# A change to a kernel

A Trainium2 kernel in raw Bass. Each change is traced through the code before it is run; then its result is given, and at the end why.

## The inputs

From the reference program:

~~~python
D_MODEL = 1024
BATCH = 1
SEQ = 2048
DEPTH = 1
D_LRU = D_MODEL // 2
D_CM = D_MODEL - D_LRU
D_MIX = D_LRU + D_CM
LRU_HEADS = 8
LRU_HEAD_DIM = D_LRU // LRU_HEADS
CM_GROUPS = 8
CONV_SHORT = 4
CONV_LONG = 31
LRU_C = 8.0
D_FF = ((8 * D_MODEL + 3 * 256 - 1) // (3 * 256)) * 256
D_IN = 2 * D_LRU + 2 * D_CM
EPS = 1e-6
kernel_name = "hymba_style_rglru_conformer_hybrid"
_drawn_inputs = setup_inputs
def setup_inputs(seed: int = 0) -> dict:
    key = jax.random.key(seed)
    ks = jax.random.split(key, 24)
    f32 = jnp.float32
    def nrm(k, shape, fan_in, scale=1.0):
        return jax.random.normal(k, shape, f32) * (scale * fan_in ** -0.5)
    def gain(k, shape):
        return 1.0 + 0.05 * jax.random.normal(k, shape, f32)
    def bias(k, shape):
        return 0.02 * jax.random.normal(k, shape, f32)
    u = jax.random.uniform(ks[9], (DEPTH, D_LRU), f32, 0.9, 0.999)
    a0 = u ** (1.0 / LRU_C)
    lru_lambda = jnp.log(a0) - jnp.log1p(-a0)
    return {
        "x": jax.random.normal(ks[0], (BATCH, SEQ, D_MODEL), f32),
        "norm_mix": gain(ks[1], (DEPTH, D_MODEL)),
        "w_in": nrm(ks[2], (DEPTH, D_MODEL, D_IN), D_MODEL),
        "conv4_w": nrm(ks[3], (DEPTH, CONV_SHORT, D_LRU), CONV_SHORT),
        "conv4_b": bias(ks[4], (DEPTH, D_LRU)),
        "gate_a_w": nrm(ks[5], (DEPTH, LRU_HEADS, LRU_HEAD_DIM, LRU_HEAD_DIM), LRU_HEAD_DIM),
        "gate_a_b": bias(ks[6], (DEPTH, D_LRU)),
        "gate_x_w": nrm(ks[7], (DEPTH, LRU_HEADS, LRU_HEAD_DIM, LRU_HEAD_DIM), LRU_HEAD_DIM),
        "gate_x_b": bias(ks[8], (DEPTH, D_LRU)),
        "lru_lambda": lru_lambda,
        "dw31_w": nrm(ks[10], (DEPTH, CONV_LONG, D_CM), CONV_LONG),
        "dw31_b": bias(ks[11], (DEPTH, D_CM)),
        "cm_ln_g": gain(ks[12], (DEPTH, D_CM)),
        "cm_ln_b": bias(ks[13], (DEPTH, D_CM)),
        "out_norm_lru": gain(ks[14], (DEPTH, D_LRU)),
        "out_norm_cm": gain(ks[15], (DEPTH, D_CM)),
        "w_out": nrm(ks[16], (DEPTH, D_MIX, D_MODEL), D_MIX, 0.5),
        "norm_ffn": gain(ks[17], (DEPTH, D_MODEL)),
        "w_gate": nrm(ks[18], (DEPTH, D_MODEL, D_FF), D_MODEL),
        "w_up": nrm(ks[19], (DEPTH, D_MODEL, D_FF), D_MODEL),
        "w_down": nrm(ks[20], (DEPTH, D_FF, D_MODEL), D_FF, 0.5),
        "norm_final": gain(ks[21], (D_MODEL,)),
    }
def setup_inputs(seed=0):
    import zlib
    import numpy as np
    out = dict(_drawn_inputs(seed))
    spreads = {}
    factors = {'gate_a_b': 8.0,
     'gate_x_b': 8.0,
     'dw31_b': 4.316,
     'cm_ln_g': 2.988,
     'cm_ln_b': 8.0,
     'out_norm_lru': 4.092,
     'out_norm_cm': 3.473,
     'norm_ffn': 3.088}
    for name, (base, spread) in spreads.items():
        noise = np.random.default_rng([zlib.crc32(name.encode()), seed]).standard_normal(out[name].shape)
        drawn = base * np.exp(spread * noise) if base else spread * noise
        out[name] = __import__('jax').numpy.asarray(drawn.astype(out[name].dtype))
    for name, factor in factors.items():
        out[name] = (out[name] * factor).astype(out[name].dtype)
    return out
~~~

## The kernel

This version passes the check below. Parts that the changes do not touch are left out, as marked.

~~~python
from contextlib import ExitStack
import concourse.bass as bass
from concourse import mybir
ALU = mybir.AluOpType
ACT = mybir.ActivationFunctionType
F32 = mybir.dt.float32
F32R = mybir.dt.float32r
BF16 = mybir.dt.bfloat16
P = 128
TILE = 512
KIB = 1024
EPS = 1e-6
LRU_C = 8.0
SCRATCH = 1024
def hybrid_block(nc, x, norm_mix, w_in, conv4_w, conv4_b, gate_a_w, gate_a_b, gate_x_w, gate_x_b,
                 lru_lambda, dw31_w, dw31_b, cm_ln_g, cm_ln_b, out_norm_lru, out_norm_cm,
                 w_out, norm_ffn, w_gate, w_up, w_down, norm_final, out):
    S, D = x.shape[1], x.shape[2]
    CH = conv4_b.shape[1]
    NJ = CH // P
    KD = D // P
# ... lines 22 to 24 left out
    NH = S // HALF
    NS = HALF // TILE
    NT = S // P
    TPH = HALF // P
    UNITS = NH * NJ
    PPAIRS = 2 * UNITS
    FI = F // P // 2
# ... lines 32 to 46 left out
    NR = R_ONC + 1
# ... lines 48 to 52 left out
    with ExitStack() as ctx:
        base = (nc.sbuf_base + 63) // 64 * 64
        def at(name, shape, dt, offset):
            return nc.alloc_sbuf_tensor_at(name, shape, dt, offset=base + offset)
        def sem(name):
            return ctx.enter_context(nc.semaphore(name))
# ... lines 59 to 62 left out
        wf_hi = [at(f"wf_hi{s}", [P, 2, KD, P], F32R, 16 * s * KIB) for s in range(2)]
        wf_lo = [at(f"wf_lo{s}", [P, 2, KD, P], F32R, (8 + 16 * s) * KIB) for s in range(2)]
# ... lines 65 to 68 left out
        w_hi = [at(f"w_hi{s}", [P, 2, KD, P], F32R, (64 + 16 * s) * KIB) for s in range(2)]
        w_lo = [at(f"w_lo{s}", [P, 2, KD, P], F32R, (72 + 16 * s) * KIB) for s in range(2)]
# ... lines 71 to 76 left out
        h2_hi = at("h2_hi", [P, KD, HALF], F32R, 64 * KIB)
        h2_lo = at("h2_lo", [P, KD, HALF], F32R, 96 * KIB)
        w_raw = [at(f"w_raw{s}", [P, 2, KD, P], F32, (128 + 8 * s) * KIB) for s in range(2)]
        t_hi = [at(f"t_hi{s}", [P, KD, P], F32R, (128 + 8 * s) * KIB) for s in range(2)]
        t_lo = [at(f"t_lo{s}", [P, KD, P], F32R, (132 + 8 * s) * KIB) for s in range(2)]
        uw = at("uw", [P, HALF], F32, 144 * KIB)
        su = at("su", [P, HALF], F32, 148 * KIB)
        ib = at("ib", [P, HALF], F32, 152 * KIB)
        sg = at("sg", [P, HALF], F32, 156 * KIB)
        dst = [at(f"dst{s}", [P, HALF], F32, (160 + 4 * s) * KIB) for s in range(2)]
        y_raw = [at(f"y_raw{n}", [P, KD, P], F32, o * KIB) for n, o in enumerate((90, 104, 144, 148))]
        y_hi = [at(f"y_hi{n}", [P, KD, P], F32R, o * KIB) for n, o in enumerate((112, 120, 152, 160))]
        y_lo = [at(f"y_lo{n}", [P, KD, P], F32R, o * KIB) for n, o in enumerate((116, 124, 156, 164))]
        wd_raw = at("wd_raw", [P, 2, D], F32, 144 * KIB)
        act_gate = [at(f"act_gate{n}", [P, TILE], F32, (152 + 2 * n) * KIB) for n in range(4)]
        xt = [at(f"xt{s}", [P, D], F32, (168 + 4 * s) * KIB) for s in range(3)]
        gw_raw = at("gw_raw", [P, NJ, 2, P], F32, 180 * KIB)
        acc2 = at("acc2", [P, HALF], F32, 180 * KIB)
        xl = at("xl", [P, HALF + 32], F32, 184 * KIB)
        glu = [at(f"glu{s}", [P, HALF + 32], F32, 184 * KIB + 4224 * (1 + s)) for s in range(2)]
        x2 = at("x2", [P, TPH, D], F32, 168 * KIB)
        nd = [at(f"nd{m}", [P, NJ, TILE], F32, o * KIB) for m, o in enumerate((168, 64, 144, 64))]
        nrs = [at(f"nrs{m}", [P, TILE], F32, o * KIB) for m, o in enumerate((176, 88, 94, 88))]
        ny = [at(f"ny{m}", [P, NJ, TILE], F32, o * KIB) for m, o in enumerate((200, 72, 152, 72))]
        nsq = [at(f"nsq{m}", [P, NJ, TILE], F32, o * KIB) for m, o in enumerate((208, 80, 160, 80))]
# ... lines 102 to 112 left out
        mean_w = small("mean_w", P)
# ... lines 114 to 119 left out
        rms = small("rms", 2 * NT)
# ... lines 121 to 130 left out
        ps = [ctx.enter_context(nc.psum_tensor(f"ps{b}", [P, TILE], F32)) for b in range(4)]
        acc = ctx.enter_context(nc.psum_tensor("acc", [P, HALF], F32))
        ps += [acc[:, 0:TILE], acc[:, TILE:HALF]]
        ps += [ctx.enter_context(nc.psum_tensor(f"ps{b}", [P, TILE], F32)) for b in (6, 7)]
        ps = [b[:, :] for b in ps]
# ... lines 136 to 152 left out
        s_aux_done = [sem(f"aux_done{b}") for b in range(2)]
# ... lines 154 to 179 left out
        s_yst = [sem(f"y_stored{s}") for s in range(2)]
        s_nld = [sem(f"norm_loaded{m}") for m in range(S // TILE)]
        s_fold = sem("chunks_summed")
        s_mean = sem("mean_done")
        s_dc = sem("centred")
        s_sq = sem("squares_ready")
        s_var = sem("var_done")
        s_nstd = sem("ln_std")
        s_dn = sem("ln_scaled")
        s_ysw = sem("swish_done")
        s_sq2 = sem("squares2_ready")
        s_sqy = sem("squares_lru_ready")
        s_rm1 = sem("rms_cm_done")
        s_rm2 = sem("rms_lru_done")
        s_rsty = sem("rms_lru_read")
        s_rsts = sem("rms_cm_read")
        s_rms = sem("rms_ready")
        s_yswst = [sem(f"swish_stored{m}") for m in range(S // TILE)]
# ... lines 198 to 200 left out
        s_out = [sem(f"out_bank_done{b}") for b in range(4)]
        s_outf = [sem(f"out_bank_read{b}") for b in range(4)]
        s_xr = [sem(f"residual_loaded{n}") for n in range(4)]
# ... lines 204 to 222 left out
        N0 = NJ + 1
        LEAD = 3
        even, odd = list(range(0, TAPS31, 2)), list(range(1, TAPS31, 2))
        TAP_ORDER = even[:LEAD]
# ... lines 227 to 233 stand in the diff
        TURN_FIRST = {(1, 0, 0): 0, (1, 0, 4): 1, (1, 1, 0): 2, (1, 1, 4): 3}
        GATES_REST = (0, 0, 5)
        NORM_BETWEEN = (1, 1, 2)
        TURN_LAST = {(0, 0, 0): NT - 2, (0, 0, 7): NT - 1}
        TURN_REST = {(0, 0, 1): 4, (0, 0, 5): 5, (0, 1, 1): 6, (0, 1, 5): 7}
        def aux_x(g):
# ... lines 240 to 246 stand in the diff
        def yb(w):
            return w % 2 + 2 * (w // TPH)
        AUX_USES = NT + NS * UNITS
        def turned(w):
            if w < TPH:
                return t_hi[w % 2], t_lo[w % 2], slice(0, P)
            return h2_hi, h2_lo, slice((w - TPH) * P, (w - TPH + 1) * P)
# ... lines 254 to 257 left out
        def _(sp_):
# ... lines 259 to 268 left out
            def load_x(g):
                if g >= 3:
                    sp_.wait_ge(s_aux_done[1], aux_x(g - 3) + 1)
                sp_.dma_start(xt[g % 3][:, :], xr[g]).then_inc(s_x[g % 3], 16)
            def store_unit(u):
# ... lines 274 to 277 left out
                sp_.dma_start(y_scr[j, :, h * HALF:(h + 1) * HALF], gel[u % 2][:, :]).then_inc(s_yst[u % 2], 16)
# ... lines 279 to 297 left out
            def load_norm(m):
                cols = slice(m * TILE, (m + 1) * TILE)
                sp_.dma_start(nd[m][:, :, :], d_scr[:, :, cols].rearrange("j p s -> p j s")).then_inc(s_nld[m], 16)
                sp_.dma_start(ny[m][:, :, :], y_scr[:, :, cols].rearrange("j p s -> p j s")).then_inc(s_nld[m], 16)
            def store_swish(m):
                cols = slice(m * TILE, (m + 1) * TILE)
                sp_.wait_ge(s_ysw, NJ * (m + 1))
                sp_.dma_start(d_scr[:, :, cols].rearrange("j p s -> p j s"), nd[m][:, :, :]).then_inc(s_yswst[m], 16)
            def units_stored(n):
                for s in range(2):
                    sp_.wait_ge(s_dst[s], 16 * n // 2)
                    sp_.wait_ge(s_yst[s], 16 * n // 2)
# ... lines 310 to 320 left out
            def load_y(w):
                if w >= 2:
                    sp_.wait_ge(s_ylo, w - 1)
                cols = slice(w * P, (w + 1) * P)
                sp_.dma_start(y_raw[yb(w)][:, 0:NJ], y_scr[:, :, cols].rearrange("j p s -> p j s")).then_inc(s_yl[w % 2], 16)
                sp_.dma_start(y_raw[yb(w)][:, NJ:KD], d_scr[:, :, cols].rearrange("j p s -> p j s")).then_inc(s_yl[w % 2], 16)
            def load_residual(w):
                i = w % TPH
                if w >= 4:
                    sp_.wait_ge(s_outf[0], w - 3)
                if w >= TPH:
                    sp_.wait_ge(s_x2st[i % 2], 16 * (i // 2 + 1))
                sp_.dma_start(x2[:, i], xr[w]).then_inc(s_xr[w % 4], 16)
            def store_h2(w):
                cols = slice(w * P, (w + 1) * P)
                sp_.wait_ge(s_hn, w + 1)
                sp_.dma_start(x2_scr[w], x2[:, w]).then_inc(s_x2st[w % 2], 16)
                sp_.wait_ge(s_h2lo, 2 * (w + 1))
                sp_.dma_start(hhi_scr[:, :, cols], f32(t_hi[w % 2][:, :, :])).then_inc(s_h2st[w % 2], 16)
                sp_.dma_start(hlo_scr[:, :, cols], f32(t_lo[w % 2][:, :, :])).then_inc(s_h2st[w % 2], 16)
            load_raw(2)
            load_raw(3)
            for u in range(UNITS):
# ... lines 344 to 364 left out
                if u == NJ:
                    units_stored(NJ)
                    sp_.wait_ge(s_aux_done[1], aux_x(NT - 1) + 1)
                    load_norm(0)
            sp_.wait_ge(s_rm2, 1)
            sp_.dma_start(g_row[:, :], norm_ffn.broadcast_to([P, D])).then_inc(s_gmix, 16)
            sp_.dma_start(gfin[:, :], norm_final.rearrange("(a d) -> a d", a=1).broadcast_to([P, D])
                          ).then_inc(s_gfin, 16)
            load_y(1)
            for w in range(3):
                load_residual(w)
            load_y(2)
            load_y(3)
            store_unit(UNITS - 1)
            load_residual(3)
            units_stored(UNITS)
# ... lines 381 to 383 left out
            for w in range(NT):
                for m, first in NORM_STEP.items():
                    if w == first + 4:
                        store_swish(m)
                        sp_.wait_ge(s_yswst[m], 16)
                        sp_.wait_ge(s_rm2, m + 1)
                        sp_.wait_ge(s_rm1, m + 1)
                if 2 <= w < NT - 2:
                    load_y(w + 2)
                if w == 3:
                    sp_.wait_ge(s_rm2, 2)
                    sp_.wait_ge(s_rm1, 2)
# ... lines 396 to 410 left out
            for h in range(NH):
# ... lines 412 to 423 left out
                if h + 1 < NH:
                    for st in range(NS):
                        cols = slice(st * TILE, (st + 1) * TILE)
                        sp_.wait_ge(s_pair[2 * st + 1], PPAIRS + 2 * FI * (h + 1))
                        sp_.dma_start(f32(h2_hi[:, :, cols]), hhi_scr[:, :, cols]).then_inc(s_h2ld[st], 16)
                        sp_.dma_start(f32(h2_lo[:, :, cols]), hlo_scr[:, :, cols]).then_inc(s_h2ld[st], 16)
                for i in range(TPH):
# ... lines 431 to 433 left out
                    if h + 1 < NH:
                        sp_.dma_start(x2[:, i], x2_scr[i]).then_inc(s_x2ld, 16)
# ... lines 436 to 438 left out
        def _(pool):
# ... lines 440 to 456 left out
            def output(u):
                pool.wait_ge(s_h, u + 1)
                g.tensor_tensor(gel[u % 2][:, :], gel[u % 2][:, :], cv[u % 2][:, :], ALU.mult).then_inc(s_fin, 1)
            split_lo(0)
            split_lo(1)
            def gated(u):
                h, j = divmod(u, NJ)
                s = u % 2
                for st in range(NS):
# ... lines 466 to 468 left out
                    g.tensor_tensor(t, t, sg[:, st * TILE:(st + 1) * TILE], ALU.mult).then_inc(s_glu, 1)
# ... lines 470 to 476 left out
            def gated_input(u):
                pool.wait_ge(s_ir, NS * (u + 1))
                pool.wait_ge(s_clo, u + 1)
                g.tensor_tensor(cv[u % 2][:, :], cv[u % 2][:, :], ib[:, :], ALU.mult).then_inc(s_ic, 1)
            def decay(u):
                pool.wait_ge(s_te, 2 * (u + 1))
                g.tensor_tensor(uw[:, :], uw[:, :], one[:, 0:1].broadcast_to([P, HALF]), ALU.add).then_inc(s_p, 1)
                pool.wait_ge(s_p, 2 * u + 1)
                g.tensor_tensor(uw[:, :], uw[:, :], su[:, :], ALU.mult).then_inc(s_p, 1)
# ... lines 486 to 488 left out
                g.tensor_tensor(su[:, :], su[:, :], uw[:, :], ALU.mult).then_inc(s_q, 1)
            def scan_input(u):
                pool.wait_ge(s_root, u + 1)
                pool.wait_ge(s_ic, u + 1)
                g.tensor_tensor(su[:, :], su[:, :], cv[u % 2][:, :], ALU.mult).then_inc(s_sic, 1)
            def complete_d(u):
                pool.wait_ge(s_dcopy, u + 1)
                g.tensor_tensor(dst[u % 2][:, :], dst[u % 2][:, :], acc2[:, :], ALU.add).then_inc(s_dadd, 1)
            def fold(m, what):
                into = ny[m] if what == "lru" else nsq[m]
                source = nd[m] if what == "mean" else into
                pool.wait_ge(*{"mean": (s_nld[m], 32), "lru": (s_sqy, m + 1), "var": (s_sq, m + 1),
                               "cm": (s_sq2, m + 1)}[what])
                g.tensor_tensor(into[:, 0:2], source[:, 0:2], source[:, 2:4], ALU.add).then_inc(s_fold, 1)
                pool.wait_ge(s_fold, folded(m, what) - 1)
                g.tensor_tensor(into[:, 0], into[:, 0], into[:, 1], ALU.add).then_inc(s_fold, 1)
            gated(0)
            for u in range(UNITS):
# ... lines 507 to 512 left out
                    decay(u - 1)
                    scan_input(u - 1)
                if u == N0:
                    fold(0, "mean")
# ... lines 517 to 524 stand in the diff
                g.tensor_tensor(c_lo[:, :], cv[u % 2][:, :], f32(c_hi[:, :]), ALU.subtract).then_inc(s_clo, 1)
                if u >= 1:
                    output(u - 1)
                if u + 1 < UNITS:
                    gated(u + 1)
            def y_lo_part(w):
# ... lines 531 to 544 stand in the diff
            fold(1, "cm")
            for w in range(3, NT):
                y_lo_part(w)
                for m, first in NORM_STEP.items():
                    if w - first == 1:
                        fold(m, "mean")
                    if w - first == 2:
                        fold(m, "var")
                        fold(m, "lru")
                    if w - first == 4:
                        fold(m, "cm")
# ... lines 556 to 571 left out
        def _(act):
# ... lines 573 to 587 left out
            def x_hi(g):
                i = g % TPH
                for b in range(2):
                    act.wait_ge(s_aux_done[b], aux_x(g) + 1)
# ... lines 592 to 595 left out
                    a.copy(h_hi[:, 4 * b:4 * b + 4, i * P:(i + 1) * P],
                           ps[6 + b].rearrange("p (k s) -> p k s", k=4)).then_inc(s_hhi, 1)
# ... lines 598 to 602 left out
            def squares_lru(m):
                act.wait_ge(s_nld[m], 32)
                a.activation(ny[m][:, :, :], ny[m][:, :, :], ACT.Square).then_inc(s_sqy, 1)
            def squares_cm(m):
                act.wait_ge(s_dc, m + 1)
                a.activation(nsq[m][:, :, :], nd[m][:, :, :], ACT.Square).then_inc(s_sq, 1)
            def norm_std(m, bank):
                act.wait_ge(s_var, m + 1)
                a.activation(nrs[m][:, :], ps[bank], ACT.Sqrt, bias=eps[:, 0:1]).then_inc(s_nstd, 1)
            def norm_rms_lru(m, bank):
                act.wait_ge(s_rm2, m + 1)
                a.activation(rms[:, 8 * m:8 * m + 8:2], ps[bank][:, 0:4], ACT.Sqrt, bias=eps[:, 0:1]).then_inc(s_rsty, 1)
            def norm_rms_cm(m, bank):
                act.wait_ge(s_rm1, m + 1)
                a.activation(rms[:, 8 * m + 1:8 * m + 8:2], ps[bank][:, 0:4], ACT.Sqrt, bias=eps[:, 0:1]).then_inc(s_rsts, 1)
            def norm_swish(m):
# ... lines 619 to 623 left out
                a.activation(nsq[m][:, :, :], nd[m][:, :, :], ACT.Square).then_inc(s_sq2, 1)
            def evacuate(u, st, first):
                s = u % 2
                cols = slice(st * TILE, (st + 1) * TILE)
                done = 2 * u + (1 if first else 2)
                act.wait_ge(s_pair[2 * st], done)
                if first:
# ... lines 631 to 633 left out
                    a.copy(glu[s][:, PAD31 + st * TILE:PAD31 + (st + 1) * TILE], ps[2 * st]).then_inc(s_free[2 * st], 1)
                else:
                    if st == 0 and u >= 1:
                        act.wait_ge(s_conv4, u)
                    a.copy(xl[:, PAD4 + st * TILE:PAD4 + (st + 1) * TILE], ps[2 * st]).then_inc(s_free[2 * st], 1)
                act.wait_ge(s_pair[2 * st + 1], done)
                if first:
                    if u >= 1:
                        act.wait_ge(s_glu, (NS + 1) * (u - 1) + st + 1)
                    a.activation(sg[:, cols], ps[2 * st + 1], ACT.Sigmoid).then_inc(s_free[2 * st + 1], 1)
                else:
                    if st == 0 and u >= 2:
                        act.wait_ge(s_yst[s], 16 * (u // 2))
                    a.activation(gel[s][:, cols], ps[2 * st + 1], ACT.Gelu_apprx_tanh).then_inc(s_free[2 * st + 1], 1)
# ... lines 648 to 659 left out
            def gates(u):
                j = u % NJ
                for st in range(NS):
                    cols = slice(st * TILE, (st + 1) * TILE)
                    act.wait_ge(s_aux_done[0], aux_g(u, st) + 1)
                    if st == 0 and u >= 1:
                        act.wait_ge(s_h, u)
                    a.activation(uw[:, cols], ps[6], ACT.Sigmoid, bias=col(j, R_BA)).then_inc(s_rr, 1)
                    act.wait_ge(s_aux_done[1], aux_g(u, st) + 1)
                    if st == 0 and u >= 1:
                        act.wait_ge(s_ic, u)
                    a.activation(ib[:, cols], ps[7], ACT.Sigmoid, bias=col(j, R_BX)).then_inc(s_ir, 1)
                act.wait_ge(s_rr, NS * (u + 1))
                if u == 0:
                    act.wait_ge(s_rate, 3)
                a.activation(su[:, :], uw[:, :], ACT.Tanh, scale=rate[:, j:j + 1]).then_inc(s_te, 1)
                a.activation(uw[:, :], uw[:, :], ACT.Exp, scale=rate2[:, j:j + 1]).then_inc(s_te, 1)
            def root(u):
                act.wait_ge(s_q, 2 * (u + 1))
                a.activation(su[:, :], su[:, :], ACT.Sqrt, scale=-1.0).then_inc(s_root, 1)
                a.activation(uw[:, :], uw[:, :], ACT.Identity, scale=-1.0, bias=1.0).then_inc(s_a, 1)
            def c_split(u):
                act.wait_ge(s_conv4, u + 1)
                if u >= 1:
                    act.wait_ge(s_aux_done[1], aux_g(u - 1, NS - 1) + 1)
# ... lines 685 to 697 left out
            for u in range(UNITS):
                evacuate(u, 0, True)
                evacuate(u, 1, True)
                if 2 * u + 2 < PPAIRS:
                    split_hi(2 * u + 2)
                if u >= NJ:
                    gates(u - 1)
                    copy_d(u - 1)
                elif u >= 1:
                    copy_d(u - 1)
                    gates(u - 1)
                if u == NJ - 1:
                    for g in range(TPH, TPH + 3):
                        x_std(g)
                if u == N0 + 2:
                    norm_swish(0)
                evacuate(u, 0, False)
                if u == NJ - 1:
# ... lines 716 to 738 left out
                if u == N0:
                    squares_lru(0)
                    squares_cm(0)
                if u == N0 + 1:
                    norm_std(0, 7)
                    norm_rms_lru(0, 6)
                if u == N0 + 2:
# ... lines 746 to 754 left out
                ins.then_inc(s_whi, 1)
            def y_split(w):
                act.wait_ge(s_yl[w % 2], 32 * (w // 2 + 1))
                if w >= 2:
# ... lines 759 to 777 stand in the diff
                if used is not None:
                    act.wait_ge(s_pair[3], used)
                a.copy(wf_hi[b][:, :, :, :], w_raw[b][:, :, :, :]).then_inc(s_whi, 1)
            def down_hi(loaded, used):
                act.wait_ge(s_wd, loaded)
                if used is not None:
                    act.wait_ge(s_out[3], used)
                a.copy(wd_hi[:, :, :], wd_raw[:, :, :]).then_inc(s_wdhi, 1)
            def h2_hi(w):
                hi, _, cols = turned(w)
# ... lines 788 to 793 left out
                for b in range(2):
                    act.wait_ge(s_tr[b], w + 1)
                    a.copy(hi[:, 4 * b:4 * b + 4, cols],
                           ps[6 + b].rearrange("p (k s) -> p k s", k=4)).then_inc(s_h2hi, 1)
            for w in range(NT):
# ... lines 799 to 815 left out
                if w == NT - 1:
                    act.wait_ge(s_out[1], NT)
# ... lines 818 to 820 left out
                act.wait_ge(s_outf[3], w + 1)
# ... lines 822 to 824 left out
            act.wait_ge(s_out[3], NT)
# ... lines 826 to 828 left out
            def gate_and_hidden(h, i, more):
                for b in range(2):
                    pairs = PPAIRS + 2 * FI * h + b + 1
                    for st in range(NS):
                        n = 2 * b + st
                        act.wait_ge(s_pair[2 * st], pairs + 2 * i)
                        a.activation(act_gate[n][:, :], ps[2 * st], ACT.Silu).then_inc(s_free[2 * st], 1)
                        act.wait_ge(s_free[2 * st + 1], pairs + 2 * i)
                        if n % 2 == 0:
                            act.wait_ge(s_out[3], NT + 4 * FI * h + 4 * i)
                        a.copy(f_hi[b][:, st * TILE:(st + 1) * TILE], act_gate[n][:, :]).then_inc(s_fhi, 1)
                    if more:
                        ffn_hi(b, 16 * (Q0 + 2 * FI * h + 4) + 32 * i, pairs + 2 * i)
            for h in range(NH):
# ... lines 843 to 847 left out
                for t in range(TPH):
                    bank, use = (2 * t + 1) % 4, (2 * t + 1) // 4
# ... lines 850 to 858 left out
        def _(dve):
# ... lines 860 to 872 left out
            def x_lo(g):
                i = g % TPH
                for b in range(2):
                    dve.wait_ge(s_hhi, 2 * g + b + 1)
                    cols = slice(i * P, (i + 1) * P)
# ... lines 878 to 917 left out
            def norm_centre(m, bank):
                dve.wait_ge(s_mean, m + 1)
                v.tensor_tensor(nd[m][:, :, :], nd[m][:, :, :], ps[bank][:, None, :].broadcast_to([P, NJ, TILE]),
                                ALU.subtract).then_inc(s_dc, 1)
            def norm_scale(m):
                dve.wait_ge(s_nstd, m + 1)
                step(v.reciprocal(nrs[m][:, :], nrs[m][:, :]))
                dve.wait_ge(s_sq, m + 1)
                v.tensor_tensor(nd[m][:, :, :], nd[m][:, :, :], nrs[m][:, None, :].broadcast_to([P, NJ, TILE]),
                                ALU.mult).then_inc(s_dn, 1)
            def norm_rms(m):
                dve.wait_ge(s_rsty, m + 1)
                dve.wait_ge(s_rsts, m + 1)
                v.reciprocal(rms[:, 8 * m:8 * m + 8], rms[:, 8 * m:8 * m + 8]).then_inc(s_rms, 1)
# ... lines 932 to 941 left out
            def scan(u):
# ... lines 943 to 948 left out
                v.tensor_tensor_scan(cv[s][:, :], uw[:, :], su[:, :], 0.0 if h == 0 else hl[:, j:j + 1],
                                     ALU.mult, ALU.add).then_inc(s_h, 1)
# ... lines 951 to 954 left out
            def put(u, place, *steps_):
                between.setdefault((u, place), []).extend(steps_)
            T0 = TPH
            for place, steps_ in ((4, (("norm", T0),)), (5, (("norm", T0 + 1),)), (6, (("norm", T0 + 2),)),
# ... lines 959 to 963 left out
                put(NJ - 1, place, *steps_)
            def w_out_lo(n):
                q = PPAIRS + n
                dve.wait_ge(s_whi, q + 1)
                for e in range(2):
                    k = 2 * n + e
                    ins = v.scalar_tensor_tensor(out=wo_lo[:, k], in0=w_raw[q % 2][:, e].rearrange("p k c -> p (k c)"),
# ... lines 971 to 976 stand in the diff
                last = [0, 0]
                for place, k in enumerate(TAP_ORDER):
                    for what, g in between.get((u, place), ()):
                        (x_norm if what == "norm" else x_lo)(g)
                    if place == {NJ - 1: CONV4_AT_X, UNITS - 1: CONV4_AT_LAST}.get(u, CONV4_AT):
                        conv4(u)
                    if place == CENTRE_AT and u == N0:
# ... lines 984 to 989 stand in the diff
                        if u == N0 + 1:
                            norm_scale(0)
                        if u == UNITS - 1:
                            norm_centre(1, 6)
                            norm_rms(0)
                    e = k % 2
                    sum_ = (acc, acc2)[e]
                    if k == 0:
# ... lines 998 to 1000 left out
                        ins = v.tensor_scalar(sum_[:, :], t[:, 0:HALF], col(j, R_DW), col(j, R_DWB), ALU.mult, ALU.add)
                    elif k == 1:
                        if u >= 1:
                            dve.wait_ge(s_dadd, u)
                        ins = v.tensor_scalar(sum_[:, :], t[:, 1:1 + HALF], col(j, R_DW + 1), None, ALU.mult)
                    else:
                        dve.wait_ge(s_dve, steps[0] if place == TAPS31 - 1 else last[e])
                        ins = v.scalar_tensor_tensor(out=sum_[:, :], in0=t[:, k:k + HALF], scalar=col(j, R_DW + k),
                                                     in1=sum_[:, :], op0=ALU.mult, op1=ALU.add)
                    if place == TAPS31 - 1:
# ... lines 1011 to 1015 left out
            for u in range(UNITS):
                conv31(u)
            scan(UNITS - 1)
            def h2_lo(w):
                i = w % TPH
                hi, lo, cols = turned(w)
                for b in range(2):
                    dve.wait_ge(s_h2hi, 2 * w + b + 1)
                    v.tensor_tensor(lo[:, 4 * b:4 * b + 4, cols], ps[6 + b].rearrange("p (k s) -> p k s", k=4),
# ... lines 1025 to 1045 stand in the diff
                    h2_lo(w - 1)
                dve.wait_ge(s_std2, w + 1)
                step(v.reciprocal(rstd[:, w:w + 1], rstd[:, w:w + 1]))
                if w == 0:
                    dve.wait_ge(s_gmix, 32)
                    dve.wait_ge(s_rm1, 1)
                if w >= 2:
                    dve.wait_ge(s_tr[1], w - 1)
                v.scalar_tensor_tensor(out=hn[w % 2][:, :], in0=x2[:, i], scalar=rstd[:, w:w + 1], in1=g_row[:, :],
                                       op0=ALU.mult, op1=ALU.mult).then_inc(s_hn, 1)
                for m, first in NORM_STEP.items():
# ... lines 1057 to 1060 left out
                    if w - first == 4:
                        norm_rms(m)
            h2_lo(NT - 1)
            def hidden(h, i):
                for b in range(2):
                    pairs = PPAIRS + 2 * FI * h + b + 1
                    for st in range(NS):
                        n = 2 * b + st
                        done = 4 * FI * h + n + 1
# ... lines 1070 to 1073 left out
                        dve.wait_ge(s_fhi, done + 4 * i)
# ... lines 1075 to 1077 left out
            def down_sum(h, i, e):
                t, dh = divmod(e, 2)
                bank, use = e % 4, e // 4
                if e == 0:
                    for q in range(4):
                        dve.wait_ge(s_outf[q], NT + 4 * FI * h + 4 * i)
                    if h:
                        dve.wait_ge(s_x2ld, 16 * TPH)
                dve.wait_ge(s_out[bank], NT + 4 * FI * h + use + 1 + 4 * i)
                v.tensor_tensor(x2[:, t, dh * TILE:(dh + 1) * TILE], x2[:, t, dh * TILE:(dh + 1) * TILE],
                                ps[4 + bank], ALU.add).then_inc(s_outf[bank], 1)
            def final_row(h, t):
# ... lines 1090 to 1096 left out
                v.scalar_tensor_tensor(out=hn[n % 2][:, :], in0=x2[:, t], scalar=rstd[:, t:t + 1], in1=gfin[:, :],
                                       op0=ALU.mult, op1=ALU.mult).then_inc(s_o, 1)
# ... lines 1099 to 1112 left out
        def _(pe):
            def product(bank, lhs, rhs, chunks, start=True, stop=True, before=None):
                for n, c in enumerate(chunks):
# ... lines 1116 to 1120 left out
                    mm = pe.matmul(bank, lhs[1](c), rhs[0](c), start=False, stop=last)
                return mm
            def pair(whi, wlo, hhi, hlo, used, tile_ready=None, turn=None):
                for st in range(NS):
                    cols = slice(st * TILE, (st + 1) * TILE)
                    if tile_ready:
                        tile_ready(st)
                    for e in range(2):
                        if used is not None:
                            pe.wait_ge(s_free[2 * st + e], used)
                        product(ps[2 * st + e],
                                (lambda k: whi[:, e, k], lambda k: wlo[:, e, k]),
                                (lambda k: hhi[:, k, cols], lambda k: hlo[:, k, cols]),
                                range(KD), before=turn and (lambda k: turn(st, e, k))).then_inc(s_pair[2 * st + e], 1)
            def turn_x(g):
                pe.wait_ge(s_xn, g + 1)
                for b in range(2):
                    free_aux(b, aux_x(g))
                    for k in range(4):
                        c = (4 * b + k) * P
                        mm = pe.transpose(ps[6 + b][:, k * P:(k + 1) * P], xt[g % 3][:, c:c + P], ident[:, :])
                    mm.then_inc(s_aux_done[b], 1)
            def free_aux(b, use):
                turned = sum(aux_x(g) < use for g in range(NT))
                gates = sum(aux_g(u, st) < use for u in range(UNITS) for st in range(NS))
                if turned:
# ... lines 1147 to 1169 stand in the diff
            for j in range(NJ):
                mm = pe.transpose(ps[3][:, j * NR:(j + 1) * NR], par_rows[0:NR, j * P:(j + 1) * P], ident[0:NR, 0:NR])
            mm.then_inc(s_part, 1)
            for g in range(1, TPH // 2):
                turn_x(g)
            def project(q):
                h, r = divmod(q, 2 * NJ)
                pe.wait_ge(s_wlo, q + 1)
                def tiles(st):
                    pe.wait_ge(s_hlo, 2 * (h * TPH + (st + 1) * TILE // P))
                    if q == 0 and st == 1:
                        pe.wait_ge(s_parc, 1)
                def turn(st, e, k):
                    if q % 2 == 1 and q > 1 and (st, e, k) == GATES_REST:
                        gates_tile(q // 2 - 1, 1)
                    if q in (2 * N0 + 2, 2 * N0 + 4) and (st, e, k) == NORM_BETWEEN:
                        pe.wait_ge(s_rr, NS * (q // 2 - 1))
                        pe.wait_ge(s_ir, NS * (q // 2 - 1))
                        if q == 2 * N0 + 2:
                            norm_mean(0, 6)
# ... lines 1190 to 1197 left out
            def gates_ready(u):
# ... lines 1199 to 1201 left out
                if u == N0:
                    pe.wait_ge(s_dc, 1)
                if u == N0 + 1:
                    pe.wait_ge(s_rsty, 1)
                    pe.wait_ge(s_nstd, 1)
                if u == N0 + 2:
                    pe.wait_ge(s_rsts, 1)
            def gates_tile(u, st):
                j = u % NJ
                cols = slice(st * TILE, (st + 1) * TILE)
                for e in range(2):
                    free_aux(e, aux_g(u, st))
                    product(ps[6 + e], (lambda c: gw_hi[:, j, e], lambda c: gw_lo[:, j, e]),
                            (lambda c: c_hi[:, cols], lambda c: c_lo[:, cols]), range(1)
                            ).then_inc(s_aux_done[e], 1)
            for u in range(UNITS):
# ... lines 1218 to 1220 left out
                    gates_tile(u - 1, 0)
                project(2 * u + 1)
            pe.wait_ge(s_rr, NS * (UNITS - 1))
            norm_sums_cm(0, 6)
# ... lines 1225 to 1239 stand in the diff
                    mm.then_inc(s_tr[b], 1)
# ... lines 1241 to 1246 stand in the diff
                for m, first in NORM_STEP.items():
                    if w - first == 2:
                        pe.wait_ge(*((s_rsts, 2) if m == 2 else (s_rsty, 3)))
                        norm_var(m, 5)
                    if w - first == 3:
                        pe.wait_ge(s_nstd, m + 1)
                        norm_sums_lru(m, 5)
                    if w - first == 4:
                        pe.wait_ge(s_dc, 4)
                        if m == 3:
                            pe.wait_ge(s_rsts, 3)
                        norm_sums_cm(m, 4)
            for w in range(NT):
# ... lines 1260 to 1269 stand in the diff
                        if w:
                            pe.wait_ge(s_outf[e], w)
                        product(ps[e],
                                (lambda k: y_hi[b][:, k], lambda k: y_lo[b][:, k]),
                                (lambda k: wo_hi[:, k, cols], lambda k: wo_lo[:, k, cols]),
# ... lines 1275 to 1283 stand in the diff
                    pe.wait_ge(s_dcopy, UNITS)
                    norm_mean(2, 4)
                if w == NORM_STEP[3]:
                    pe.wait_ge(s_dc, 3)
                    norm_mean(3, 4)
# ... lines 1289 to 1292 left out
            def last_tiles(st):
                pe.wait_ge(s_h2lo, 2 * (TPH + (st + 1) * TILE // P))
                for e in range(2):
                    pe.wait_ge(s_outf[2 * st + e], NT)
            def iteration(h, i, first=False):
# ... lines 1298 to 1304 left out
                for t0 in range(0, TPH, 2):
                    for c in range(2):
# ... lines 1307 to 1310 left out
                        for e in range(4):
                            t, dh = t0 + e // 2, e % 2
                            rows, cols = slice(t * P, (t + 1) * P), slice(dh * TILE, (dh + 1) * TILE)
                            if c == 0:
                                pe.wait_ge(s_outf[e], NT + 4 * FI * h + t0 // 2 + 4 * i)
                            mm = product(ps[4 + e], (lambda n: f_hi[n][:, rows], lambda n: f_lo[n][:, rows]),
                                         (lambda n: wd_hi[:, n, cols], lambda n: wd_lo[:, n, cols]),
                                         [c], start=c == 0, stop=c == 1)
                            if c == 1:
                                mm.then_inc(s_out[e], 1)
            pe.wait_ge(s_rsty, 4)
# ... lines 1322 to 1347 left out
~~~

## The check

Each version is built for the chip and then run in the instruction-level simulator with its race detector on. The run must end, and the outputs must be finite and agree with the reference within bounds. A version can fail by a data race, a semaphore race, a deadlock, NaN or inf, wrong values, a read of memory that it has not written, or a refusal by the build. The simulator fills memory that was never written with NaN and refuses most reads of bytes that still belong to an earlier tile.

## Change 1, to the kernel above

~~~diff
--- before.py
+++ after.py
@@ -227,7 +227,8 @@
         for n in range(len(odd)):
             TAP_ORDER += [odd[n]] + even[LEAD + n:LEAD + n + 1]
         CONV4_AT, SCAN_AT, CENTRE_AT, LATE_AT = 19, 21, 24, 27
-        W_OUT_AT = (16, 18, 24, 26)
+        W_OUT_AT = (14, 16, 19, 21)
+        ROW0_AT = 28
         CONV4_AT_X = 17
         CONV4_AT_LAST, SCAN_AT_LAST = 12, 13
         NORM_STEP = {2: 2, 3: 4}
@@ -240,7 +241,7 @@
             return g if g < TPH else g + NS * (NJ - 1)
         def aux_g(u, st):
             return (TPH if u < NJ - 1 else NT) + NS * u + st
-        FOLDS = [(m, what) for m in range(2) for what in ("mean", "lru", "var", "cm")]
+        FOLDS = [(0, "mean"), (0, "lru"), (0, "var"), (1, "cm")]
         FOLDS += [(2, "mean"), (2, "var"), (2, "lru"), (3, "mean"), (2, "cm"), (3, "var"), (3, "lru"), (3, "cm")]
         def folded(m, what):
             return 2 * (FOLDS.index((m, what)) + 1)
@@ -517,8 +518,6 @@
                 if u == N0 + 1:
                     fold(0, "lru")
                     fold(0, "var")
-                if u == N0 + 2:
-                    fold(0, "cm")
                 if 2 * u + 3 < PPAIRS:
                     split_lo(2 * u + 3)
                 pool.wait_ge(s_chi, u + 1)
@@ -531,14 +530,11 @@
                 pool.wait_ge(s_yhi, w + 1)
                 g.tensor_tensor(y_lo[yb(w)][:, :, :], y_raw[yb(w)][:, :, :], f32(y_hi[yb(w)][:, :, :]),
                                 ALU.subtract).then_inc(s_ylo, 1)
-            fold(1, "mean")
+            y_lo_part(0)
             gated_input(UNITS - 1)
-            y_lo_part(0)
             decay(UNITS - 1)
             y_lo_part(1)
-            fold(1, "lru")
             scan_input(UNITS - 1)
-            fold(1, "var")
             y_lo_part(2)
             complete_d(UNITS - 1)
             output(UNITS - 1)
@@ -759,19 +755,19 @@
                     act.wait_ge(s_out[3], w - 1)
                 a.copy(y_hi[yb(w)][:, :, :], y_raw[yb(w)][:, :, :]).then_inc(s_yhi, 1)
             w_out_hi(0)
+            y_split(0)
             w_out_hi(1)
             gates(UNITS - 1)
-            y_split(0)
             w_out_hi(2)
             w_out_hi(3)
             squares_lru(1)
             y_split(1)
+            root(UNITS - 1)
+            y_split(2)
             squares_cm(1)
-            root(UNITS - 1)
+            norm_rms_lru(1, 7)
             copy_d(UNITS - 1)
-            y_split(2)
-            norm_std(1, 7)
-            norm_rms_lru(1, 6)
+            norm_std(1, 6)
             Q0 = PPAIRS + WOQ
             def ffn_hi(b, loaded, used):
                 act.wait_ge(s_w[b], loaded)
@@ -971,6 +967,23 @@
                                                  scalar=w_out_gain(k), in1=f32(wo_hi[:, k]),
                                                  op0=ALU.mult, op1=ALU.subtract)
                 ins.then_inc(s_wlo, 1)
+            def add_row(w):
+                if w == 4:
+                    norm_rms(1)
+                if w % 4 == 0:
+                    dve.wait_ge(s_rms, w // 4 + 1)
+                dve.wait_ge(s_xr[w % 4], 16 * (w // 4 + 1))
+                row = x2[:, w % TPH]
+                for group in range(2):
+                    for dh in range(2):
+                        e = 2 * group + dh
+                        cols = slice(dh * TILE, (dh + 1) * TILE)
+                        dve.wait_ge(s_out[e], w + 1)
+                        if group:
+                            dve.wait_ge(s_outf[dh], w + 1)
+                        v.scalar_tensor_tensor(out=row[:, cols], in0=ps[e],
+                                               scalar=rms[:, 2 * w + group:2 * w + group + 1],
+                                               in1=row[:, cols], op0=ALU.mult, op1=ALU.add).then_inc(s_outf[e], 1)
             def conv31(u):
                 j = u % NJ
                 t = glu[u % 2]
@@ -984,6 +997,8 @@
                         norm_centre(0, 6)
                     if u >= 1 and place == (SCAN_AT_LAST if u == UNITS - 1 else SCAN_AT):
                         scan(u - 1)
+                    if u == UNITS - 1 and place == ROW0_AT:
+                        add_row(0)
                     if u == UNITS - 1 and place in W_OUT_AT:
                         w_out_lo(W_OUT_AT.index(place))
                     if place == LATE_AT:
@@ -1025,21 +1040,8 @@
                                     f32(hi[:, 4 * b:4 * b + 4, cols]), ALU.subtract).then_inc(s_h2lo, 1)
             for w in range(NT):
                 i, g = w % TPH, w
-                if w == 4:
-                    norm_rms(1)
-                if w % 4 == 0:
-                    dve.wait_ge(s_rms, w // 4 + 1)
-                dve.wait_ge(s_xr[w % 4], 16 * (w // 4 + 1))
-                for group in range(2):
-                    for dh in range(2):
-                        e = 2 * group + dh
-                        cols = slice(dh * TILE, (dh + 1) * TILE)
-                        dve.wait_ge(s_out[e], w + 1)
-                        if group:
-                            dve.wait_ge(s_outf[dh], w + 1)
-                        v.scalar_tensor_tensor(out=x2[:, i, cols], in0=ps[e],
-                                               scalar=rms[:, 2 * g + group:2 * g + group + 1],
-                                               in1=x2[:, i, cols], op0=ALU.mult, op1=ALU.add).then_inc(s_outf[e], 1)
+                if w:
+                    add_row(w)
                 if w == 0:
                     norm_scale(1)
                 if w >= 1:
@@ -1147,23 +1149,34 @@
                     pe.wait_ge(s_hlo, 2 * (turned - 1) + b + 1)
                 if gates:
                     pe.wait_ge(s_rr if b == 0 else s_ir, gates)
+            def summed(m, what):
+                if (m, what) in FOLDS:
+                    pe.wait_ge(s_fold, folded(m, what))
+                    return (ny if what == "lru" else nsq)[m], 1
+                tile, ready = {"mean": (nd[m], s_nld[m]), "lru": (ny[m], s_sqy),
+                               "var": (nsq[m], s_sq), "cm": (nsq[m], s_sq2)}[what]
+                pe.wait_ge(ready, 32 if what == "mean" else m + 1)
+                return tile, NJ
+            def norm_rows(m, what, bank, done):
+                tile, chunks = summed(m, what)
+                for j in range(chunks):
+                    mm = pe.matmul(ps[bank], mean_w[:, :], tile[:, j], start=j == 0, stop=j == chunks - 1)
+                mm.then_inc(done, 1)
+            def norm_columns(m, what, bank, done):
+                tile, chunks = summed(m, what)
+                for t in range(TILE // P):
+                    for j in range(chunks):
+                        mm = pe.matmul(ps[bank][:, t:t + 1], tile[:, j, t * P:(t + 1) * P], mean_w[:, 0:1],
+                                       start=j == 0, stop=j == chunks - 1)
+                mm.then_inc(done, 1)
             def norm_mean(m, bank):
-                pe.wait_ge(s_fold, folded(m, "mean"))
-                pe.matmul(ps[bank], mean_w[:, :], nsq[m][:, 0], start=True, stop=True).then_inc(s_mean, 1)
+                norm_rows(m, "mean", bank, s_mean)
             def norm_var(m, bank):
-                pe.wait_ge(s_fold, folded(m, "var"))
-                pe.matmul(ps[bank], mean_w[:, :], nsq[m][:, 0], start=True, stop=True).then_inc(s_var, 1)
-            def norm_sums(bank, squares, done):
-                for t in range(TILE // P):
-                    mm = pe.matmul(ps[bank][:, t:t + 1], squares[:, 0, t * P:(t + 1) * P], mean_w[:, 0:1],
-                                   start=True, stop=True)
-                mm.then_inc(done, 1)
+                norm_rows(m, "var", bank, s_var)
             def norm_sums_lru(m, bank):
-                pe.wait_ge(s_fold, folded(m, "lru"))
-                norm_sums(bank, ny[m], s_rm2)
+                norm_columns(m, "lru", bank, s_rm2)
             def norm_sums_cm(m, bank):
-                pe.wait_ge(s_fold, folded(m, "cm"))
-                norm_sums(bank, nsq[m], s_rm1)
+                norm_columns(m, "cm", bank, s_rm1)
             pe.wait_ge(s_init, 10)
             turn_x(0)
             pe.wait_ge(s_par, 16 * 11)
@@ -1225,15 +1238,13 @@
             gates_ready(UNITS - 1)
             for st in range(NS):
                 gates_tile(UNITS - 1, st)
-            free_aux(0, AUX_USES)
-            norm_mean(1, 6)
             def turn_h2(w):
                 pe.wait_ge(s_hn, w + 1)
                 for b in range(2):
                     if w:
                         pe.wait_ge(s_h2lo, 2 * (w - 1) + b + 1)
                     else:
-                        pe.wait_ge(s_rsty if b == 0 else s_nstd, 2)
+                        pe.wait_ge(s_nstd if b == 0 else s_rsty, 2)
                     for k in range(4):
                         c = (4 * b + k) * P
                         mm = pe.transpose(ps[6 + b][:, k * P:(k + 1) * P], hn[w % 2][:, c:c + P], ident[:, :])
@@ -1241,6 +1252,12 @@
             for b in range(4):
                 pe.wait_ge(s_free[b], PPAIRS)
             def norm_steps(w):
+                if w == 0:
+                    free_aux(0, AUX_USES)
+                    norm_mean(1, 6)
+                if w == 1:
+                    pe.wait_ge(s_dc, 2)
+                    norm_var(1, 6)
                 if w == NORM_STEP[2] + 1:
                     pe.wait_ge(s_dcopy, UNITS)
                     norm_sums_cm(1, 5)
@@ -1260,10 +1277,10 @@
                 b = yb(w)
                 pe.wait_ge(s_ylo, w + 1)
                 for group in range(2):
+                    if group:
+                        norm_steps(w)
                     if w == 0:
                         pe.wait_ge(s_wlo, PPAIRS + WOQ // 2 * (group + 1))
-                    if group:
-                        norm_steps(w)
                     for dh in range(2):
                         e = 2 * group + dh
                         cols = slice(dh * TILE, (dh + 1) * TILE)
@@ -1275,9 +1292,7 @@
                                 range(group * NJ, (group + 1) * NJ)).then_inc(s_out[e], 1)
                 if w == 0:
                     free_aux(1, AUX_USES)
-                    norm_var(1, 7)
-                    pe.wait_ge(s_dc, 2)
-                    norm_sums_lru(1, 6)
+                    norm_sums_lru(1, 7)
                 if 1 <= w < NT - 1:
                     turn_h2(w - 1)
                 if w == NORM_STEP[2]:
~~~

### Trace

1. The diff, in order.
 - `W_OUT_AT` moves from (16,18,24,26) to (14,16,19,21), and `ROW0_AT = 28` is new.
 - `FOLDS` loses (0,"cm") and (1,"mean"/"lru"/"var"). This renumbers `s_fold`.
 - Pool drops `fold(0,"cm")` and the three folds of m=1. `y_lo_part(0)` now precedes `gated_input(UNITS-1)`.
 - ScalarE: `y_split(0)` moves in front of `gates(UNITS-1)`. `root`, `y_split(2)` and `squares_cm(1)` are reordered, and the banks of the m=1 statistics swap (std 6, lru 7).
 - VectorE: `add_row` is new, with row 0 inside `conv31(7)`.
 - PE: `summed`, `norm_rows` and `norm_columns` are new. The m=1 statistics move into `norm_steps(0)` and `norm_steps(1)`, `turn_h2(0)`'s guards swap, and `norm_steps` now precedes the `s_wlo` wait.

2. Sizes: `acc[:, TILE:HALF]` beside 512-column banks gives HALF=1024. So NJ=4, KD=8, UNITS=8, PPAIRS=16, N0=5, TPH=8 and NT=16.

3. Fold counts. Pool's order is (0,mean) at u=5, (0,lru) and (0,var) at u=6, then `fold(1,"cm")`. The list now reads the same, so `folded` gives 2, 4, 6, 8, and m=2,3 follow from 10. The inner wait `folded(m, what) - 1` matches the first increment of each pair. This closes.

4. Unfolded sums. `norm_rows` accumulates 4 chunks with start only at j=0. `norm_columns` runs start..stop for each column t before the next t. The Trainium skill's PSUM page says that a starting matmul clears bits and not data over the bank, so finished columns survive. Waits are `s_nld[m]` 32, `s_sqy`, `s_sq` or `s_sq2` at m+1, each produced by the op that writes the tile read. This closes.

5. Can `add_row(0)` at place 28 deadlock VectorE?
 - It needs `s_out[0..3]` ≥ 1. PE's row 0 needs `s_ylo` 1 and `s_wlo` 18 (place 16), then `norm_mean(1,6)`, then `s_wlo` 20 (place 21).
 - `norm_centre(1,6)` at place 27 needs `s_mean` 2, which PE supplies after group 0 and without any later VectorE work.
 - `s_rms` 1 comes from `norm_rms(0)` at place 27. `s_xr[0]` comes from `load_residual(0)`, issued before SP's `load_y(2)`.
 - x2[:,0] is at 168..172 KiB, away from acc2 (180..184). The VectorE sums in `acc` hold banks 4 and 5, while row 0 holds 0..3.
 No cycle appears.

6. Banks 6 and 7 for m=1. Bank 6 carries mean, which `norm_centre` reads; var at w=1 waits `s_dc` 2; then `norm_std(1,6)` reads. Bank 7 carries the lru sums after `free_aux(1, AUX_USES)`, read by `norm_rms_lru(1,7)`. `turn_h2(0)` waits `s_nstd` for b=0 and `s_rsty` for b=1, so the swapped guards agree with the swapped banks.

7. The moved y splits: who owned the bytes of y_hi[0] and y_lo[0]? These are `(112, 120, ...)` and `(116, 124, ...)`, so 112..116 and 116..120 KiB. The declarations at lines 71 to 76 are left out, so the owner is worked out from what remains.
 - Eight 4 KiB unit buffers have no printed address: cv[2], gel[2], c_hi, c_lo, gw_hi and gw_lo.
 - Printed or sized neighbours during the units: h_hi and h_lo need 32 KiB each below 64; w_hi/w_lo fill 64..96; w_raw fills 128..144; uw, su, ib, sg and dst fill 144..168; xt, acc2, xl and glu run to about 196.4; ny[0] and nsq[0] take 200..216.
 - What remains is 96..128, exactly 32 KiB for those eight. The gap 196.4..200 is under 4 KiB.
 y_raw[0] squeezed in at 90 and y_raw[1] at 104 fit a full 96..128 area.

8. Which of the eight are dead when row 0 is split? During unit 7, cv[1] and gel[1] live until `output(7)` and its store. c_hi, c_lo, gw_hi and gw_lo live until PE's `gates_tile(7,1)`. Only cv[0] and gel[0], those of unit 6, can be dead, once `output(6)` and its store are done. Three slots are wanted early: y_raw[1] (loaded after `s_rm2` 1), y_hi[0] and y_lo[0]. At least one must therefore fall on a slot that is still live, perhaps an operand of the last gates. The natural order (cv 96, gel 104, c_hi 112, c_lo 116, gw 120) puts y_hi[0] on c_hi and y_lo[0] on c_lo, with y_raw[1] on gel[0].

9. What ordered this before? ScalarE ran `gates(UNITS - 1)` first. Its `act.wait_ge(s_aux_done[0], aux_g(u, st) + 1)` and the matching bank-1 wait, for st=0 and 1, prove that PE finished reading c_hi, c_lo and gw. Pool's `y_lo_part(0)` stood behind `gated_input(7)`, whose `s_ir` 16 carries the same fact. After the change ScalarE does `w_out_hi(0)`, `y_split(0)`, `w_out_hi(1)`, `gates(7)`. `y_split(0)` prints one wait, `s_yl[0]` 32, and its `s_out[3]` guard applies only for w ≥ 2.

10. Can the load supply the missing order? `load_y(0)` fills 90..94 inside w_lo[1], which asks for pair 15, and it needs the stored swish of m=0. On PE, both pair 15 and `norm_sums_cm(0, 6)` come before `gates_tile(UNITS - 1, st)`. So neither proves that the gate matmuls have read anything. Its exact line is left out. If it did wait for the last gates, a cycle would follow: `gates_tile(7,1)` waits through `free_aux` for `s_rr` 15, which ScalarE raises only in `gates(7)`, behind `y_split(0)`.

11. The concrete clash. PE's `gates_tile(7,0)` reads c_hi[:,0:512] while ScalarE's copy into y_hi[0] may already be under way, and nothing orders the two. `gates_tile(7,1)` reads columns 512..1023 after `s_rr` 15, hence after the copy, and would take y data as the convolved input. Pool's y_lo[0] write has the same loss: it waits only `s_yhi` 1, which no longer implies the gates. The Trainium skill's overview says that the engines run in parallel and synchronize only through semaphores.

12. Remaining places. `root(7)` ahead of `squares_cm(1)` waits `s_q` 16 from Pool's `decay(7)`, which needs `s_te` from gates(7), already issued. `squares_cm(1)` waits `s_dc` 2 from place 27. Both close.

13. Weighing: counts, banks and the VectorE insertion hold. The early y splits lost the waits that protected the last unit's gate operands. The addresses are inferred from a full map rather than read. An unordered write against PE's read is the likeliest first report; wrong gate values would follow in the same place, and a cycle is possible only if an unseen load wait exists. The forecast is a data race.

Verdict before the run: it fails with a data race (chance of passing: 17 in 100).

### Result

The version read memory that it had not written, or went out of bounds.

~~~text
RuntimeError: Attempt to read data for sbuf tensor c_hi_71 (id: 28) accessed memory that's potentially conflicting with
  - y_hi0_93 (line 56, 
~~~

## Trying a fix

Step 11 found it: `c_hi_71` (id 28) is the operand still to be read by `gates_tile(7, st)`, and `y_hi_93` is the early `y_split(0)` output. Line 56 is the allocation in `at`; the message is cut there. `y_split(0)` must follow `gates(UNITS - 1)`; Pool then inherits that order through `s_yhi`.

~~~diff
--- before.py
+++ after.py
@@ -756,7 +756,7 @@
                 a.copy(y_hi[yb(w)][:, :, :], y_raw[yb(w)][:, :, :]).then_inc(s_yhi, 1)
             w_out_hi(0)
-            y_split(0)
             w_out_hi(1)
             gates(UNITS - 1)
+            y_split(0)
             w_out_hi(2)
             w_out_hi(3)
~~~

The four bank waits inside `gates(7)` now precede the `y_hi[0]` write, and `s_yhi` 1 carries them to Pool's `y_lo[0]` write. `y_lo_part(0)` may stay ahead of `gated_input(7)`, since `gates(7)` needs only `s_ic` 7. The new risk is a hidden cycle if the unseen `load_y(0)` wait needs later Pool work, or a race in the moved statistics of m=1. The printed waits for row 0, both banks and the folds close, so passing is likelier. Chance of passing: 80 in 100.

The patched version passed the check.

The patched version passes, so `y_split(0)` may not precede `gates(UNITS - 1)` here. The patch cures the fault and gives up the early split of row 0; the other moves stay. It was not run on a chip. The forecast's "needs only `s_ic` 7" is false: `gates(7)` also waits for `s_h` 7 and both `s_aux_done` counts. The tensor that the try calls `y_hi_93` is `y_hi0_93` in the message, the tile `y_hi[0]`. No other printed place needs mending.

## Why change 1 failed

The deciding rule is in the check: the simulator "refuses most reads of bytes that still belong to an earlier tile". `gates_tile(7,1)` waits for `s_rr` 15, and ScalarE raises that count only in `gates(7)`, behind the early copy. So this read follows the overwrite on every schedule. Before the change the bank waits in `gates(7)` stood ahead of the copy. The message shows that the two tensors share bytes; how many is not printed, since the address of `c_hi` is in left-out lines, and it does not say which instruction was reading. If the shared bytes reach columns 512 to 1023, as in step 8's map, a chip would be harmed on every schedule: the last gates would multiply y data. Bytes shared only in the first half would be a race with `gates_tile(7,0)`.

The trace in hindsight. Step 13 went wrong: "an unordered write against PE's read is the likeliest first report". Steps 8 to 11 reached the real pair, and step 11 had already shown that `gates_tile(7,1)` waits for `s_rr` 15, "hence after the copy". That is an ordered read of overwritten bytes, and the check's text says that most such reads are refused. Setting step 11's count beside that sentence would have put the reported failure beside the data race in the forecast. Step 1 says too much with "The m=1 statistics move into `norm_steps(0)` and `norm_steps(1)`": only the mean and the variance move there, while the lru sums stay behind row 0 and the cm sums were in `norm_steps` before.

Step 8's "natural order" was a guess. The message bears out `y_hi[0]` over `c_hi`; `y_lo[0]` on `c_lo` and `y_raw[1]` on `gel[0]` are not confirmed by it. The patched version leaves all these addresses alone and passes, so the order of the split was enough to mend.

To carry over. When a write into reused bytes is moved ahead of the step that proved the old reader done, check whether that reader itself waits on a later instruction of the writing engine. If it does, and the increment it waits for shows the write complete, the stale read is certain, and this check refuses most such reads as reads of another tile's bytes. If it does not, and nothing else orders the two, the write and the read still race, so either way the lost order has to be restored or the write given other bytes.
